# A change to a kernel

A Trainium2 kernel in Tile. Each change is traced through the code before it is run; then its result is given, and at the end why.

## The inputs

From the reference program:

~~~python
D_MODEL = 1024
BATCH = 1
SEQ = 512
DEPTH = 2
N_HEADS = 16
HEAD_DIM = 64
ATTN_WIDTH = N_HEADS * HEAD_DIM
DILATED_PATTERNS = ((128, 1), (512, 4), (2048, 16))
N_GROUPS = len(DILATED_PATTERNS)
FOX_Q_BLOCK = 128
ROT_DIM = HEAD_DIM // 4
ROPE_THETA = 500000.0
D_FF = -(-8 * D_MODEL // (3 * 256)) * 256
RMS_EPS = 1e-6
NEG_INF = -1e30
N_MIXERS = 2
N_A_LAYERS = (DEPTH + 1) // 2
N_B_LAYERS = DEPTH // 2
N_LRU = (DEPTH + 1) // 2
N_RET = DEPTH // 2
D_RNN = 3 * D_MODEL // 2
N_GATE_BLOCKS = 16
BLOCK_W = D_RNN // N_GATE_BLOCKS
CONV_W = 4
C_RG = 8.0
RET_HEADS = D_MODEL // 256
QK_HEAD = 256
V_HEAD = 2 * QK_HEAD
QK_DIM = RET_HEADS * QK_HEAD
V_DIM = RET_HEADS * V_HEAD
CHUNK = 128
ROPE_BASE = 10000.0
GN_EPS = 1e-5
_drawn_inputs = setup_inputs
def setup_inputs(seed=0):
    out = dict(first_inputs(seed))
    for name, value in second_inputs(seed + 1).items():
        if name != "x":
            out[name + "_2"] = value
    return out
def setup_inputs(seed=0):
    import zlib
    import numpy as np
    out = dict(_drawn_inputs(seed))
    spreads = {}
    factors = {'a_norm': 3.685, 'b_norm': 3.298, 'lru_b_a_2': 8.0, 'lru_b_x_2': 7.492}
    for name, (base, spread) in spreads.items():
        noise = np.random.default_rng([zlib.crc32(name.encode()), seed]).standard_normal(out[name].shape)
        drawn = base * np.exp(spread * noise) if base else spread * noise
        out[name] = __import__('jax').numpy.asarray(drawn.astype(out[name].dtype))
    for name, factor in factors.items():
        out[name] = (out[name] * factor).astype(out[name].dtype)
    return out
~~~

## The kernel

This version passes the check below.

~~~python
import math
from contextlib import ExitStack, contextmanager
import numpy as np
import concourse.bass as bass
import concourse.tile as tile
from concourse import bass_isa, mybir
from concourse._compat import with_exitstack
F32 = mybir.dt.float32
F32R = mybir.dt.float32r
AF = mybir.ActivationFunctionType
ALU = mybir.AluOpType
RED = bass_isa.ReduceOp
P = 128
S = 512
HALF = S // 2
D = 1024
KC = D // P
NPAIR = 8
NF = 22
DFF = NF * P
DRNN = 1536
NCH = DRNN // P
RMS_EPS = 1e-6
GN_EPS = 1e-5
NEG = -1e30
UNIT = 1024
_PAR = {}
_npar = 0
for _name, _n in (
    ("a_norm", 8), ("ffn0", 8), ("b_norm", 8), ("ffn1", 8), ("final", 8), ("pre0", 8),
    ("post0", 8), ("pre1", 8), ("post1", 8), ("conv_w", 48), ("conv_b", 12), ("b_a", 12),
    ("b_x", 12), ("lam", 12), ("b_f", 16),
):
    _PAR[_name] = (_npar, _n)
    _npar += _n
NPAR = _npar
_CST = {}
_ncst = 0
for _name, _n in (
    ("ident", 128), ("ones", 128), ("tri", 128), ("mask0", 384), ("mask1", 128), ("mask2", 128),
    ("foxmask", 512), ("rotc", 512), ("rots", 512), ("cos", 512), ("sin", 512), ("decay", 2048),
):
    _CST[_name] = (_ncst, _n)
    _ncst += _n
NCST = _ncst
NKEEP = 384
NUNITS = 352 + 12 + 16 + 8
PSB = {"mm": 3, "sc": 2, "pv": 2, "sm": 1}
CYCLE = ("mm", "sc", "pv", "mm", "sc", "pv", "mm")
@with_exitstack
def block_kernel(ctx: ExitStack, tc: tile.TileContext, xT, wall, par_d, cst_d, outT, rec):
    nc = tc.nc
    V, A, G, T = nc.vector, nc.scalar, nc.gpsimd, nc.tensor
    keep = ctx.enter_context(tc.tile_pool(name="keep", bufs=1))
    hp = ctx.enter_context(tc.tile_pool(name="hp", bufs=1))
    wp = ctx.enter_context(tc.tile_pool(name="wp", bufs=3))
    small = ctx.enter_context(tc.tile_pool(name="small", bufs=6))
    pp = ctx.enter_context(tc.tile_pool(name="pp", bufs=1, space=bass.MemoryType.PSUM))
    uid = [0]
    where = {}
    def nm(s):
        uid[0] += 1
        return f"{s}{uid[0]}"
    @contextmanager
    def room(name, **tags):
        with tc.tile_pool(name=name, bufs=1) as pool:
            was = {t: where.get(t) for t in tags}
            for t, n in tags.items():
                where[t] = (pool, n)
            yield
            where.update(was)
    def gen(tag, dt=F32, cols=S):
        pool, n = where[tag]
        return pool.tile([P, cols], dt, tag=tag, name=nm(tag), bufs=n)
    ctx.enter_context(room("base", x=16, t=5, c=4, n=4))
    turn = [0]
    def psum(tag="mm"):
        if tag == "any":
            turn[0] += 1
            tag = CYCLE[turn[0] % len(CYCLE)]
        return pp.tile([P, S], F32, tag=tag, name=nm("ps"), bufs=PSB[tag])
    def sm(n):
        return small.tile([P, n], F32, tag=f"sm{n}", name=nm("sm"))
    def f32(t):
        return t.bitcast(F32)
    units = {}
    wpos = [0]
    def issue(u, n=UNIT):
        if u in units or u >= NUNITS:
            return
        hi = wp.tile([P, UNIT], F32R, tag="wh", name=nm("wh"))
        lo = wp.tile([P, UNIT], F32R, tag="wl", name=nm("wl"))
        third = where.get("third") if u % 3 == 2 else None
        units[u] = (hi, lo)
        if third == "x":
            n = S
        elif not third:
            raw = wp.tile([P, UNIT], F32, tag="wr", name=nm("wr"), bufs=2)
        for c in range(0, UNIT, n):
            cs = slice(c, c + n)
            if third:
                raw = gen(third, cols=n)
            r = raw if third else raw[:, cs]
            nc.sync.dma_start(r, wall[u][:, cs])
            A.copy(hi[:, cs], r)
            V.tensor_tensor(lo[:, cs], r, f32(hi[:, cs]), ALU.subtract)
            yield
    def wget(spec, width=P):
        a = wpos[0]
        wpos[0] += width
        u, c = a // UNIT, a % UNIT
        assert c + width <= UNIT
        rec.append((a, width, spec))
        for n in range(3):
            for _ in issue(u + n):
                pass
        hi, lo = units[u]
        return hi[:, c : c + width], lo[:, c : c + width]
    def wblk(name, k, c0, width=P):
        return wget((name, k * P, c0), width)
    def mm3(o, w, x, start, stop):
        T.matmul(o, w[0], x[0], start=start, stop=False)
        T.matmul(o, w[0], x[1], start=False, stop=False)
        T.matmul(o, w[1], x[0], start=False, stop=stop)
    def proj(name, c0, xs, tag="any", o=None, tok=None):
        first = o is None
        if first:
            o = psum(tag)
        n = len(xs)
        for k in range(n):
            w = wblk(name, k, c0)
            if tok is None:
                mm3(o, w, xs[k], k == 0, k == n - 1)
            else:
                ts_ = slice(tok * HALF, (tok + 1) * HALF)
                mm3(o[:, ts_], w, [x[:, ts_] for x in xs[k]], k == 0 and first, k == n - 1 and not first)
        return o
    cst = keep.tile([P, NKEEP], F32, tag="cst", name="cst")
    par = keep.tile([P, NPAR], F32, tag="par", name="par")
    def C(name):
        o, n = _CST[name]
        return cst[:, o : o + n]
    def pcol(name, i):
        o, _ = _PAR[name]
        return par[:, o + i : o + i + 1]
    ident, ones = C("ident"), C("ones")
    h = [hp.tile([P, S], F32, tag=f"h{k}", name=f"h{k}") for k in range(KC)]
    one = keep.tile([P, 1], F32, tag="one", name="one")
    V.memset(one, 1.0)
    A.sqrt(one, one)
    first = issue(0, S)
    next(first)
    nc.sync.dma_start(par, par_d)
    for k in range(KC):
        if k == 4:
            next(first)
        nc.sync.dma_start(h[k], xT[k * P : (k + 1) * P, :])
    list(issue(1))
    def load_const(name, i=0, tag="c", cols=S, q=nc.gpsimd):
        o, _ = _CST[name]
        t = gen(tag, cols=cols)
        q.dma_start(t, cst_d[:, o + i * S : o + i * S + cols])
        return t
    nc.sync.dma_start(cst, cst_d[:, :NKEEP])
    def split(src, gcol, tag):
        hi = gen(tag, F32R)
        lo = gen(tag, F32R)
        split_to((hi, lo), src, gcol)
        return hi, lo
    made = [None]
    def last_act():
        return made[0].ins
    def split_to(parts, src, gcol, sl=slice(None)):
        hi, lo, src = parts[0][:, sl], parts[1][:, sl], src[:, sl]
        if gcol is None:
            A.copy(hi, src)
            V.tensor_tensor(lo, src, f32(hi), ALU.subtract)
        else:
            made[0] = A.activation(hi, src, AF.Copy, scale=gcol)
            V.scalar_tensor_tensor(lo, src, gcol, f32(hi), ALU.mult, ALU.subtract)
    class SumSq:
        def __init__(self, n=S, eng=G):
            self.acc, self.n, self.eng = None, n, eng
        def add(self, src, scale=None, last=False):
            sq = gen("n")[:, : self.n]
            if scale is None:
                A.activation(sq, src, AF.Square)
            else:
                A.activation(sq, src, AF.Square, scale=scale)
            if self.acc is None:
                self.acc = sq
            elif last:
                self.acc = self.acc, sq
            else:
                self.eng.tensor_tensor(self.acc, self.acc, sq, ALU.add)
    def colsums(accs, perm=False):
        o = psum("sm")
        ls, n = [], 0
        for parts in accs:
            parts = parts if isinstance(parts, tuple) else (parts,)
            for a in parts:
                m = a.shape[1] // P
                ls += [(n + t, a[:, t * P : (t + 1) * P]) for t in range(m)]
                if perm:
                    v = a.rearrange("p (l c) -> p c l", c=4)
                    ls += [(n + 4 + c, v[:, c, :]) for c in range(4)]
            n += m + (4 if perm else 0)
        for i, (t, l) in enumerate(ls):
            T.matmul(o[:, t : t + 1], l, ones[:, 0:1], start=(i == 0), stop=(i == len(ls) - 1), skip_group_check=True)
        return o[:, :n]
    def rsqrt_cols(v, n):
        s = sm(8)[:, :n]
        A.sqrt(s, v)
        r = sm(8)[:, :n]
        V.reciprocal(r, s)
        t = sm(8)[:, :n]
        V.tensor_tensor(t, r, r, ALU.mult)
        V.tensor_tensor(t, t, v, ALU.mult)
        V.tensor_scalar(t, t, -0.5, 1.5, ALU.mult, ALU.add)
        r2 = small.tile([P, 8], F32, tag="rc", name=nm("rc"))[:, :n]
        V.tensor_tensor(r2, r, t, ALU.mult)
        return r2
    def bcast(rc, rb):
        n = rb.shape[1] // P
        dg = gen("n")
        for t in range(n):
            V.tensor_scalar(dg[:, t * P : (t + 1) * P], ident, rc[:, t : t + 1], None, ALU.mult)
        o = psum("sm")
        T.matmul(o[:, : n * P], ones, dg[:, : n * P], start=True, stop=True)
        A.copy(rb, o[:, : n * P])
        return rb
    class Factor:
        def __init__(self, acc, n, eps, perm=False, rb=None, tag="c"):
            self.args = acc, n, eps, perm
            self.rb, self.tag = rb, tag
        def one(self):
            acc, n, eps, perm = self.args
            o = colsums([acc], perm)
            m = o.shape[1]
            v = sm(8)[:, :m]
            V.tensor_scalar(v, o, 1.0 / n, eps, ALU.mult, ALU.add)
            self.rc = rsqrt_cols(v, m)
            return self
        def two(self):
            if self.rb is None:
                self.rb = gen(self.tag)
            bcast(self.rc, self.rb)
            return self
    xs = []
    ss = SumSq(eng=V)
    for k in range(KC):
        xs.append(split(h[k], pcol("a_norm", k), "x"))
    with tc.issue_after(last_act()):
        for k in range(KC):
            ss.add(h[k])
    fac = Factor(ss.acc, D, RMS_EPS, perm=True)
    rotc, rots = load_const("rotc", q=nc.sync), load_const("rots", q=nc.sync)
    shuf = [8 + i for i in range(8)] + list(range(8)) + list(range(16, 32))
    def pv_(t):
        return t.rearrange("p (l c) -> p c l", c=4)
    def cv_(t):
        return t.rearrange("p (c l) -> p c l", c=4)
    def rot_evac(o, permuted):
        a, b = gen("t"), gen("t")
        V.tensor_tensor(a, o, rotc, ALU.mult)
        V.stream_shuffle(b, o, shuf)
        G.tensor_tensor(b, b, rots, ALU.mult)
        q = gen("q")
        if permuted:
            V.tensor_tensor(cv_(q), pv_(a), pv_(b), ALU.add)
        else:
            V.tensor_tensor(q, a, b, ALU.add)
        return q
    def v_tile(tag, n, ws, order, rcol):
        vt = gen(tag, cols=4 * n * 192)
        v4 = vt.rearrange("p (t q x) -> p t q x", t=4, x=192)
        for t in range(4):
            G.memset(v4[:, t, :, 64:128], 1.0)
        po = [psum(), psum()]
        for k in range(KC):
            w = wget((ws, k), 256)
            for t in range(4):
                l = [(pv_(x)[:, t, :] if order else x[:, t * P : (t + 1) * P]) for x in xs[k]]
                mm3(po[t // 2][:, (t % 2) * 256 : (t % 2 + 1) * 256], l, w, k == 0 and t % 2 == 0, k == KC - 1 and t % 2 == 1)
        for t in range(4):
            src = po[t // 2][:, (t % 2) * 256 : (t % 2 + 1) * 256].rearrange("p (q e d) -> p q e d", q=n, e=2)
            dst = v4[:, t].rearrange("p q (e d) -> p q e d", e=3)[:, :, 0:3:2, :]
            A.activation(dst, src, AF.Copy, scale=rcol(t))
        return v4
    def finish(pvps):
        rd, ov = gen("u"), gen("u")
        A.copy(rd[0:64], pvps[0][64:128])
        A.copy(rd[64:128], pvps[1][0:64])
        V.reciprocal(rd, rd)
        V.tensor_tensor(ov[0:64], pvps[0][0:64], rd[0:64], ALU.mult)
        V.tensor_tensor(ov[64:128], pvps[1][64:128], rd[64:128], ALU.mult)
        return ov
    def resid(m, o, gname, ss, xs):
        V.tensor_tensor(h[m], o, h[m], ALU.add)
        if xs is not None:
            xs.append(split(h[m], pcol(gname, m), "x"))
            ss.add(h[m])
    def out_part(name, ys, k0, k1, gname=None, ss=None, xs=None):
        for m in range(KC):
            o = psum()
            for k in range(k0, k1):
                mm3(o, wblk(name, k, m * P), ys[k], k == k0, k == k1 - 1)
            resid(m, o, gname, ss, xs)
    room1 = room("p1", o=12, q=10, v0=2, v1=2, s=2, u=5, mk=1)
    room1.__enter__()
    mk = load_const("mask0", tag="mk", cols=640, q=nc.sync)
    mask0, mask1, mask2 = mk[:, :384], mk[:, 384:512], mk[:, 512:640]
    ovT = []
    v0 = None
    W4 = (64, 64, 64, 32)
    def qk_proj(p):
        out = {}
        for g in (1, 2, 0):
            tq, tk = {1: ("mm", "mm"), 2: ("mm", "sc"), 0: ("sc", "pv")}[g] if p == 0 else ("mm", "mm")
            q = proj("a_w_in", g * 3072 + p * P, xs, tq)
            if p == 0 and g == 1:
                fac.one()
            k = proj("a_w_in", g * 3072 + 1024 + p * P, xs, tk)
            if p == 0 and g == 1:
                fac.two()
                V.tensor_tensor(rotc, rotc, fac.rb, ALU.mult)
                V.tensor_tensor(rots, rots, fac.rb, ALU.mult)
            out[g] = rot_evac(q, True), rot_evac(k, g > 0)
        return out
    def scores(qk):
        ps_ = []
        for hh in range(2):
            r = slice(64 * hh, 64 * hh + 64)
            s = gen("s", cols=1920)
            s1, s2, sa, sb = s[:, 0:512], s[:, 512:1024], s[:, 1024:1536], s[:, 1536:1920]
            for g, dst, mk in ((1, s1, mask1), (2, s2, mask2)):
                o = psum("sc")
                q, k = qk[g]
                for c in range(4):
                    cs = slice(c * P, (c + 1) * P)
                    T.matmul(o[:, cs], k[r, cs], q[r, cs], start=(c == 0), stop=(c == 3), skip_group_check=True)
                V.scalar_tensor_tensor(
                    dst.rearrange("p (c l) -> p c l", c=4), cv_(o), 0.125,
                    mk.unsqueeze(1).to_broadcast([P, 4, P]), ALU.mult, ALU.add)
            q0, k0 = qk[0]
            qv = cv_(q0)
            oa, ob = psum("sc"), psum("sc")
            for j in range(4):
                o, c0 = ((oa, 0), (oa, 256), (ob, 0), (ob, 256))[j]
                w = W4[j]
                T.matmul(o[:, c0 : c0 + 4 * w].rearrange("p (c l) -> p c l", c=4), k0[r, j * P : (j + 1) * P],
                         qv[r, :, 32 * j : 32 * j + w], start=(j % 2 == 0), stop=(j % 2 == 1), skip_group_check=True)
            V.scalar_tensor_tensor(
                sa.rearrange("p (j x) -> p j x", j=2), oa.rearrange("p (j x) -> p j x", j=2), 0.125,
                mask0[:, :256].unsqueeze(1).to_broadcast([P, 2, 256]), ALU.mult, ALU.add)
            V.scalar_tensor_tensor(sb, ob[:, :384], 0.125, mask0, ALU.mult, ALU.add)
            mx = gen("u")
            V.tensor_tensor(mx, s1, s2, ALU.max)
            mv = cv_(mx)
            sj = [s[:, 1024 + 256 * j : 1024 + 256 * j + 4 * W4[j]].rearrange("p (c l) -> p c l", c=4) for j in range(4)]
            for j in range(4):
                m_ = mv[:, :, 32 * j : 32 * j + W4[j]]
                V.tensor_tensor(m_, m_, sj[j], ALU.max)
            mb = gen("u")
            G.partition_all_reduce(mb, mx, P, RED.max)
            sv = s[:, 0:1024].rearrange("p (g x) -> p g x", g=2)
            V.tensor_tensor(sv, sv, mb.unsqueeze(1).to_broadcast([P, 2, S]), ALU.subtract)
            mbv = cv_(mb)
            for j in range(4):
                V.tensor_tensor(sj[j], sj[j], mbv[:, :, 32 * j : 32 * j + W4[j]], ALU.subtract)
            A.activation(s[:, :1920], s[:, :1920], AF.Exp)
            ps_.append((s1, s2, sj))
        return ps_
    def weigh(p, ps_, v0, v1):
        pvps = []
        for hh in range(2):
            s1, s2, sj = ps_[hh]
            vs_ = slice(64 * hh, 64 * hh + 128)
            pvp = psum("pv")
            for g, src in ((1, s1), (2, s2)):
                for c in range(4):
                    cs = slice(c * P, (c + 1) * P)
                    T.matmul(pvp[:, cs], v1[:, c, g - 1, vs_], src[:, cs], start=(g == 1 and c == 0), stop=False, skip_group_check=True)
            pvv = cv_(pvp)
            for j in range(4):
                T.matmul(pvv[:, :, 32 * j : 32 * j + W4[j]], v0[:, j, p % 2, vs_], sj[j], start=False, stop=(j == 3), skip_group_check=True)
            pvps.append(pvp)
        ov = finish(pvps)
        hi, lo = gen("o", F32R), gen("o", F32R)
        A.copy(pv_(hi), cv_(ov))
        V.tensor_tensor(pv_(lo), cv_(ov), pv_(f32(hi)), ALU.subtract)
        ovT.append((hi, lo))
    todo = None
    for p in range(NPAIR):
        qk = qk_proj(p)
        if todo:
            weigh(*todo)
        if p == 5:
            out_part("a_w_out", ovT, 0, 3)
        ps_ = scores(qk)
        v1 = v_tile("v1", 2, ("v12", p), True, lambda t: fac.rc[:, 4 + t : 5 + t])
        if p % 2 == 0:
            v0 = v_tile("v0", 2, ("v0", p), False, lambda t: fac.rc[:, t : t + 1])
        todo = p, ps_, v0, v1
    weigh(*todo)
    out_part("a_w_out", ovT, 3, 6)
    ss0, nxs = SumSq(), []
    out_part("a_w_out", ovT, 6, 8, "ffn0", ss0, nxs)
    xs = nxs
    room1.__exit__(None, None, None)
    def ffn(i, ss, xs, after):
        fac = Factor(ss.acc, D, RMS_EPS)
        with room(f"f{i}", a=28, wr3=1):
            for half in range(2):
                act = []
                for f in range(half * 11, half * 11 + 11):
                    og = proj(f"gu{i}", f * P, xs)
                    if f == 0:
                        fac.one()
                    ou = proj(f"gu{i}", DFF + f * P, xs)
                    if f == 0:
                        rb = fac.two().rb
                    gs, us = gen("t"), gen("t")
                    V.tensor_tensor(gs, og, rb, ALU.mult)
                    A.activation(gs, gs, AF.Silu)
                    V.tensor_tensor(us, ou, rb, ALU.mult)
                    V.tensor_tensor(us, us, gs, ALU.mult)
                    act.append(split(us, None, "a"))
                for m in range(KC):
                    o = psum("any")
                    for k in range(11):
                        mm3(o, wblk(f"down{i}", half * 11 + k, m * P), act[k], k == 0, k == 10)
                    V.tensor_tensor(h[m], o, h[m], ALU.add)
                    if half == 1:
                        after(m)
    ss, nxs = SumSq(), []
    def after0(m):
        nxs.append(split(h[m], pcol("b_norm", m), "x"))
        ss.add(h[m])
    ffn(0, ss0, xs, after0)
    xs = nxs
    zps = psum("sc")
    wz = wget(("z",), P)
    wpos[0] += UNIT - P
    for k in range(KC):
        cs = slice(16 * k, 16 * k + 16)
        mm3(zps[:16, :], [w[:, cs] for w in wz], xs[k], k == 0, k == KC - 1)
    qk0 = proj("b_w_in", 0, xs, "mm"), proj("b_w_in", 1024, xs, "mm")
    fac = Factor(ss.acc, D, RMS_EPS).one()
    rc = fac.rc
    z16 = gen("t")[:16]
    A.copy(z16, zps[:16])
    zt = psum("sc")
    for t in range(4):
        T.transpose(zt[:, 16 * t : 16 * t + 16], z16[:, t * P : (t + 1) * P], ident[:16, :16])
    z = sm(64)
    b_f = par[:, _PAR["b_f"][0] : _PAR["b_f"][0] + 16]
    for t in range(4):
        cs = slice(16 * t, 16 * t + 16)
        V.scalar_tensor_tensor(z[:, cs], zt[:, cs], rc[:, t : t + 1], b_f, ALU.mult, ALU.add)
    def log1p_exp_negabs(z, u, w, t):
        V.tensor_scalar(u, z, -1.0, None, ALU.mult)
        V.tensor_tensor(u, u, z, ALU.min)
        A.activation(u, u, AF.Exp)
        V.tensor_scalar(w, u, 2.0, None, ALU.add)
        V.reciprocal(t, w)
        V.tensor_tensor(w, u, t, ALU.mult)
        V.tensor_tensor(t, w, w, ALU.mult)
        V.tensor_scalar(u, t, 1.0 / 15, None, ALU.mult)
        for n in (13, 11, 9, 7, 5, 3):
            V.scalar_tensor_tensor(u, u, 1.0 / n, t, ALU.add, ALU.mult)
        V.scalar_tensor_tensor(u, u, 1.0, w, ALU.add, ALU.mult)
        V.tensor_scalar(u, u, 2.0, None, ALU.mult)
    nlf, w_, t_ = sm(64), sm(64), sm(64)
    log1p_exp_negabs(z, nlf, w_, t_)
    V.tensor_scalar(z, z, 0.0, None, ALU.min)
    V.tensor_tensor(nlf, nlf, z, ALU.subtract)
    cps = psum("sc")
    for t in range(4):
        cs = slice(16 * t, 16 * t + 16)
        for u in range(t + 1):
            T.matmul(cps[:, cs], C("tri") if u == t else ones, nlf[:, 16 * u : 16 * u + 16], start=(t == 0 and u == 0),
                     stop=(t == 3 and u == 3), skip_group_check=True)
    ncol = keep.tile([P, 64], F32, tag="ncol", name="ncol")
    V.tensor_copy(ncol, cps[:, :64])
    rb = fac.two().rb
    rb8 = gen("c")
    scaled = V.tensor_scalar(rb8, rb, 0.125, None, ALU.mult)
    with tc.issue_after(scaled.ins):
        fin = keep.tile([P, 16], F32, tag="fin", name="fin")
        gF, gF0 = fin[:, 0:8], fin[:, 8:16]
        o1, o2 = _PAR["final"][0], _PAR["pre0"][0]
        V.tensor_copy(gF, par[:, o1 : o1 + 8])
        V.tensor_tensor(gF0, par[:, o1 : o1 + 8], par[:, o2 : o2 + 8], ALU.mult)
        lo_ = _PAR["lam"][0]
        lam = par[:, lo_ : lo_ + 12]
        c8 = keep.tile([P, 12], F32, tag="c8", name="c8")
        nc8 = keep.tile([P, 12], F32, tag="nc8", name="nc8")
        w12, t12 = sm(12), sm(12)
        log1p_exp_negabs(lam, c8, w12, t12)
        V.tensor_scalar(t12, lam, -1.0, 0.0, ALU.mult, ALU.max)
        V.tensor_tensor(c8, c8, t12, ALU.add)
        V.tensor_scalar(c8, c8, 8.0, None, ALU.mult)
        V.tensor_scalar(nc8, c8, -1.0, None, ALU.mult)
    room2 = room("p2", o=16, q=5, v0=2, s=6, u=5, fm=1)
    room2.__enter__()
    foxmask = load_const("foxmask", tag="fm")
    ovT = []
    JO = (0, 512, 896, 1152, 1280)
    def fox_qk(p):
        qo, ko = qk0 if p == 0 else (proj("b_w_in", p * P, xs, "mm"), proj("b_w_in", 1024 + p * P, xs, "mm"))
        q, k = gen("q"), gen("q")
        V.tensor_tensor(q, qo, rb8, ALU.mult)
        V.tensor_tensor(k, ko, rb, ALU.mult)
        return q, k
    def fox_scores(p, q, k):
        ps_ = []
        for hh in range(2):
            r = slice(64 * hh, 64 * hh + 64)
            hd = 2 * p + hh
            s = gen("s", cols=1280)
            sj = [s[:, JO[j] : JO[j + 1]] for j in range(4)]
            for js in ((0,), (1,), (2, 3)):
                o = psum("sc")
                for j in js:
                    c0 = 256 if j == 3 else 0
                    T.matmul(o[:, c0 : c0 + S - P * j], k[r, j * P : (j + 1) * P], q[r, j * P :],
                             start=(j < 3), stop=(j != 2), skip_group_check=True)
                for j in js:
                    c0, n = (256 if j == 3 else 0), S - P * j
                    V.scalar_tensor_tensor(sj[j], o[:, c0 : c0 + n], ncol[:, 16 * j + hd : 16 * j + hd + 1], foxmask[:, :n], ALU.add, ALU.add)
            mx = gen("u")
            G.tensor_copy(mx[:, :P], sj[0][:, :P])
            V.tensor_tensor(mx[:, P:], sj[0][:, P:], sj[1], ALU.max)
            for j in (2, 3):
                V.tensor_tensor(mx[:, j * P :], mx[:, j * P :], sj[j], ALU.max)
            mb = gen("u")
            G.partition_all_reduce(mb, mx, P, RED.max)
            for j in range(4):
                V.tensor_tensor(sj[j], sj[j], mb[:, j * P :], ALU.subtract)
            A.activation(s, s, AF.Exp)
            ps_.append(sj)
        return ps_
    def fox_weigh(p, ps_, v0):
        pvps = []
        for hh in range(2):
            sj = ps_[hh]
            pvp = psum("pv")
            for j in range(4):
                T.matmul(pvp[:, j * P :], v0[:, j, p % 2, 64 * hh : 64 * hh + 128], sj[j], start=(j == 0), stop=(j == 3), skip_group_check=True)
            pvps.append(pvp)
        ovT.append(split(finish(pvps), None, "o"))
    todo = []
    for p in range(NPAIR):
        qk = fox_qk(p)
        if len(todo) == 2:
            fox_weigh(*todo.pop(0))
        ps_ = fox_scores(p, *qk)
        if p % 2 == 0:
            v0 = v_tile("v0", 2, ("vb", p), False, lambda t: rc[:, t : t + 1])
        todo.append((p, ps_, v0))
    fox_weigh(*todo[0])
    fox_weigh(*todo[1])
    out_part("b_w_out", ovT, 0, 5)
    ss1, nxs = SumSq(), []
    out_part("b_w_out", ovT, 5, 8, "ffn1", ss1, nxs)
    xs = nxs
    room2.__exit__(None, None, None)
    ss, ss2, nxs = SumSq(), SumSq(), []
    def after1(m):
        nxs.append(split(h[m], gF0[:, m : m + 1], "x"))
        ss.add(h[m])
        ss2.add(h[m], gF[:, m : m + 1])
    ffn(1, ss1, xs, after1)
    xs = nxs
    lru_o = [proj("lru_in", 0, xs)]
    co = colsums([ss.acc, ss2.acc])
    v = sm(8)
    V.tensor_scalar(v, co[:, :8], 1.0 / D, None, ALU.mult)
    v1 = sm(8)[:, :4]
    V.tensor_scalar(v1, v[:, :4], RMS_EPS, None, ALU.add)
    r1 = rsqrt_cols(v1, 4)
    v2 = sm(8)[:, :4]
    V.tensor_tensor(v2, r1, r1, ALU.mult)
    V.tensor_tensor(v2, v2, v[:, 4:8], ALU.mult)
    V.tensor_scalar(v2, v2, RMS_EPS, None, ALU.add)
    r2 = rsqrt_cols(v2, 4)
    V.tensor_tensor(r2, r2, r1, ALU.mult)
    lru_o.append(proj("lru_in", P, xs))
    r12 = bcast(r2, gen("c"))
    xb = [None] * NCH
    xsp = [None] * NCH
    hs = [None] * NCH
    def lru_x(j):
        o = lru_o[j] if j < 2 else proj("lru_in", j * P, xs)
        t = gen("t")
        V.tensor_tensor(t, o, r12, ALU.mult)
        y = gen("y")
        A.activation(y, t, AF.Identity, scale=pcol("conv_w", 36 + j), bias=pcol("conv_b", j))
        for i in (1, 2):
            V.scalar_tensor_tensor(y[:, i:], t[:, : S - i], pcol("conv_w", (3 - i) * 12 + j), y[:, i:], ALU.mult, ALU.add)
        G.tensor_scalar(t, t, pcol("conv_w", j), None, ALU.mult)
        G.tensor_tensor(y[:, 3:], t[:, : S - 3], y[:, 3:], ALU.add)
        xb[j] = y
        xsp[j] = split(y, None, "xs")
    WIN = ((0, 1), (0, 1, 2), (1, 2))
    last = [None]
    def tabled(*args, **kw):
        if last[0] is None:
            last[0] = A.activation(*args, **kw)
        else:
            with tc.issue_after(last[0].ins):
                last[0] = A.activation(*args, **kw)
    def lru_gates(q):
        rs, is_ = [], []
        for g, bias in (("wa", "b_a"), ("wx", "b_x")):
            for a in range(3):
                o = psum("any")
                for n, b in enumerate(WIN[a]):
                    mm3(o, wget((g, 3 * q + b, 3 * q + a)), xsp[3 * q + b], n == 0, n == len(WIN[a]) - 1)
                t = gen("ri")
                tabled(t, o, AF.Sigmoid, bias=pcol(bias, 3 * q + a))
                (rs if g == "wa" else is_).append(t)
        for a in range(3):
            j = 3 * q + a
            G.tensor_tensor(is_[a], is_[a], xb[j], ALU.mult)
        als, ths = [], []
        for a in range(3):
            j = 3 * q + a
            al, th = gen("ri"), gen("hs")
            tabled(al, rs[a], AF.Exp, scale=nc8[:, j : j + 1])
            tabled(th, rs[a], AF.Tanh, scale=c8[:, j : j + 1])
            a2 = rs[a]
            A.activation(a2, al, AF.Square)
            V.scalar_tensor_tensor(th, a2, 1.0, th, ALU.add, ALU.mult)
            als.append(al)
            ths.append(th)
        for a in range(3):
            tabled(ths[a], ths[a], AF.Sqrt)
        for a in range(3):
            V.tensor_tensor(ths[a], ths[a], is_[a], ALU.mult)
            V.tensor_tensor_scan(ths[a], als[a], ths[a], 0.0, ALU.mult, ALU.add)
            hs[3 * q + a] = ths[a]
    room3 = room("p3", hs=12, wr3=1)
    room3.__enter__()
    where["third"] = "wr3"
    gate = []
    def lru_gate(j, tag="t"):
        o = proj("lru_in", DRNN + j * P, xs)
        t = gen(tag)
        V.tensor_tensor(t, o, r12, ALU.mult)
        return t
    room3g = room("p3g", g=4)
    room3g.__enter__()
    with room("p3a", y=6, xs=12, ri=9):
        for q in range(5):
            if q < 4:
                for j in range(3 * q, 3 * q + 3):
                    lru_x(j)
            if q > 0:
                gate.append(lru_gate(q - 1, "g"))
            if q > 0:
                lru_gates(q - 1)
    room3b = room("p3b", ys=24)
    room3b.__enter__()
    ys = []
    r1b = bcast(r1, gen("c"))
    for j in range(NCH):
        t = gate[j] if j < len(gate) else lru_gate(j)
        if 0 < j <= KC:
            m = j - 1
            V.scalar_tensor_tensor(h[m], h[m], gF[:, m : m + 1], r1b, ALU.mult, ALU.mult)
        tabled(t, t, AF.Silu)
        G.tensor_tensor(t, t, hs[j], ALU.mult)
        ys.append(split(t, None, "ys"))
    def post_proj(name, gname, ys, tok, new, mid):
        ss = SumSq(HALF)
        ts_ = slice(tok * HALF, (tok + 1) * HALF)
        os = []
        for m in range(KC):
            if m == 2:
                mid()
            o = psum("any")
            n = len(ys)
            for k in range(n):
                mm3(o[:, :HALF], wblk(name, k, m * P), [y[:, ts_] for y in ys[k]], k == 0, k == n - 1)
            os.append(new())
            ss.add(o[:, :HALF], last=(m == KC - 1))
            A.activation(os[m], o[:, :HALF], AF.Copy, scale=pcol(gname, m))
        return os, Factor(ss.acc, D, RMS_EPS, rb=gen("n")[:, :HALF])
    xs = []
    rb, rcs = gen("c"), []
    def lru_resid(tok, os, fac):
        ts_ = slice(tok * HALF, (tok + 1) * HALF)
        rp = fac.one().two().rb
        yield
        ss = SumSq(HALF)
        for m in range(KC):
            (G if m % 2 else V).tensor_tensor(os[m], os[m], rp, ALU.mult)
            V.tensor_tensor(h[m][:, ts_], h[m][:, ts_], os[m], ALU.add)
            if tok == 0:
                xs.append((gen("x", F32R), gen("x", F32R)))
            split_to(xs[m], h[m], pcol("pre1", m), ts_)
            ss.add(h[m][:, ts_], last=(m == KC - 1))
            yield
        f = Factor(ss.acc, D, RMS_EPS, rb=rb[:, ts_]).one().two()
        rcs.extend([f.rc[:, 0:1], f.rc[:, 1:2]])
    pair = []
    def new_os():
        if not pair:
            t = gen("t")
            pair.extend((t[:, :HALF], t[:, HALF:]))
        return pair.pop(0)
    first = post_proj("lru_out", "post0", ys, 0, new_os, lambda: None)
    second = post_proj("lru_out", "post0", ys, 1, new_os, lambda: list(lru_resid(0, *first)))
    room3b.__exit__(None, None, None)
    where["third"] = None
    room3g.__exit__(None, None, None)
    room3.__exit__(None, None, None)
    cosr, sinr = load_const("cos"), load_const("sin")
    def rot_half(o1, o2):
        a, b = gen("t"), gen("t")
        V.tensor_tensor(a, o1, cosr, ALU.mult)
        V.tensor_tensor(b, o1, sinr, ALU.mult)
        c, d = gen("t"), gen("t")
        V.tensor_tensor(c, o2, sinr, ALU.mult)
        V.tensor_tensor(d, o2, cosr, ALU.mult)
        G.tensor_tensor(a, a, c, ALU.subtract)
        G.tensor_tensor(d, d, b, ALU.add)
        return split(a, None, "q"), split(d, None, "q")
    def v_part(hd, vps, ts_):
        for kk in range(KC):
            w = wblk("ret_in", kk, 2048 + hd * 512, 512)
            for t in ts_:
                l = [x[:, t * P : (t + 1) * P] for x in xs[kk]]
                mm3(vps[t], l, w, kk == 0, kk == KC - 1)
    room4 = room("p4", y1=16)
    room4.__enter__()
    room4a = room("p4a", q=11, v=9, sc=8, dec=1)
    room4a.__enter__()
    y1 = []
    vs, dec = [None] * 4, None
    def ret_v(hd, vps, ts_):
        v_part(hd, vps, ts_)
        for t in ts_:
            vs[t] = split(vps[t], rcs[t], "v")
    def ret_qk(hd):
        cq = (hd * 256, hd * 256 + P, 1024 + hd * 256, 1024 + hd * 256 + P)
        if hd > 0:
            q = rot_half(proj("ret_in", cq[0], xs, "mm"), proj("ret_in", cq[1], xs, "mm"))
            return q, rot_half(proj("ret_in", cq[2], xs, "mm"), proj("ret_in", cq[3], xs, "mm"))
        ret_v(0, [psum("pv"), psum("pv")], (0, 1))
        steps = lru_resid(1, *second)
        next(steps)
        qo = [psum(x) for x in ("mm", "mm", "mm", "sc")]
        for tok in range(2):
            sl = slice(tok * HALF, (tok + 1) * HALF)
            for i, c in enumerate(cq):
                for k in range(KC):
                    mm3(qo[i][:, sl], wblk("ret_in", k, c), [x[:, sl] for x in xs[k]], k == 0 and tok == 0, k == KC - 1 and tok == 1)
                if tok == 0:
                    next(steps), next(steps)
            for _ in steps:
                pass
        V.tensor_tensor(cosr, cosr, rb, ALU.mult)
        V.tensor_tensor(sinr, sinr, rb, ALU.mult)
        return rot_half(qo[0], qo[1]), rot_half(qo[2], qo[3])
    def ret_scores(qs, ks, dec):
        sc = []
        for j in range(4):
            n = S - P * j
            o = psum("sc")
            for c in range(2):
                mm3(o[:, :n], [x[:, j * P : (j + 1) * P] for x in ks[c]], [x[:, j * P :] for x in qs[c]], c == 0, c == 1)
            t = gen("t")
            V.tensor_tensor(t[:, :n], o[:, :n], dec[:, :n], ALU.mult)
            parts = gen("sc", F32R), gen("sc", F32R)
            split_to(parts, t, None, slice(0, n))
            sc.append([x[:, :n] for x in parts])
        return sc
    def ret_out(sc):
        os = []
        for e in range(4):
            o = psum("pv")
            for j in range(4):
                mm3(o[:, j * P :], [x[:, e * P : (e + 1) * P] for x in vs[j]], sc[j], j == 0, j == 3)
            t = gen("y1")
            A.copy(t, o)
            os.append(t)
        acc = gen("n")
        G.tensor_tensor(acc, os[0], os[1], ALU.add)
        V.tensor_tensor(acc, acc, os[2], ALU.add)
        V.tensor_tensor(acc, acc, os[3], ALU.add)
        return os, acc
    def ret_mean(os, acc):
        mo = psum("sm")
        T.matmul(mo, ones, acc, start=True, stop=True)
        ss = SumSq()
        for e in range(4):
            V.scalar_tensor_tensor(os[e], mo, -1.0 / 512, os[e], ALU.mult, ALU.add)
            ss.add(os[e])
        return Factor(ss.acc, 512, GN_EPS, tag="n")
    def ret_norm(os, f):
        gb = f.two().rb
        for e in range(4):
            V.tensor_tensor(os[e], os[e], gb, ALU.mult)
        y1.extend(os)
    sc = None
    for hd in range(5):
        if hd < 4:
            qs, ks = ret_qk(hd)
            dec = load_const("decay", hd, "dec")
        if hd > 0:
            os, acc = ret_out(sc)
        if hd < 4:
            if hd == 0:
                ret_v(0, [None, None, psum("mm"), psum("sc")], (2, 3))
            else:
                vps = [psum(x) for x in ("mm", "mm", "mm", "sc")]
                v_part(hd, vps, range(4))
                f = ret_mean(os, acc)
                for t in range(4):
                    vs[t] = split(vps[t], rcs[t], "v")
                f.one()
            sc = ret_scores(qs, ks, dec)
            if hd > 0:
                ret_norm(os, f)
    room4a.__exit__(None, None, None)
    room4b = room("p4b", ys=32)
    room4b.__enter__()
    f = None
    ys = []
    for i in range(16):
        o = proj("ret_in", 4096 + i * P, xs)
        if i == 0:
            f = ret_mean(os, acc)
        elif i == 1:
            f.one()
        elif i == 2:
            ret_norm(os, f)
        t = gen("t")
        V.tensor_tensor(t, o, rb, ALU.mult)
        A.activation(t, t, AF.Silu)
        G.tensor_tensor(t, t, y1[i], ALU.mult)
        ys.append(split(t, None, "ys"))
    def put(tok, os, fac):
        ts_ = slice(tok * HALF, (tok + 1) * HALF)
        rp = fac.one().two().rb
        with tc.manual_schedule(engines={V.engine, G.engine}):
            for m in range(KC):
                E = G if m in (2, 5) else V
                E.tensor_tensor(os[m], os[m], rp, ALU.mult)
                E.tensor_tensor(os[m], os[m], h[m][:, ts_], ALU.add)
                nc.sync.dma_start(outT[m * P : (m + 1) * P, ts_], os[m])
    new_os = lambda: gen("y1")[:, :HALF]
    where["third"] = "x"
    first = post_proj("ret_out", "post1", ys, 0, new_os, lambda: None)
    second = post_proj("ret_out", "post1", ys, 1, new_os, lambda: put(0, *first))
    put(1, *second)
    room4b.__exit__(None, None, None)
    room4.__exit__(None, None, None)
    assert (wpos[0] + UNIT - 1) // UNIT == NUNITS, wpos[0] / UNIT
def _constants():
    f = np.float32
    out = np.zeros((P, NCST), f)
    def put(name, a):
        o, n = _CST[name]
        out[:, o : o + n] = a
    put("ident", np.eye(P, dtype=f))
    put("ones", np.ones((P, P), f))
    put("tri", np.triu(np.ones((P, P), f)))
    kk = np.arange(P)[:, None]
    c, l = np.divmod(np.arange(256), 64)
    d = (4 * l + c)[None, :] - kk
    m64 = np.where((d >= 0) & (d <= 128), 0.0, NEG).astype(f)
    c, l = np.divmod(np.arange(128), 32)
    d = (4 * l + c)[None, :] - kk
    m32 = np.where((d >= 0) & (d <= 128), 0.0, NEG).astype(f)
    put("mask0", np.concatenate([m64, m32], 1))
    d = np.arange(P)[None, :] - kk
    put("mask1", np.where(d >= 0, 0.0, NEG).astype(f))
    put("mask2", np.where((d >= 0) & (d % 4 == 0), 0.0, NEG).astype(f))
    put("foxmask", np.where(np.arange(S)[None, :] - kk >= 0, 0.0, NEG).astype(f))
    pos = np.arange(S, dtype=f)
    inv = f(500000.0) ** (-np.arange(8, dtype=f) * f(2.0) / f(16))
    ang = pos[None, :] * inv[:, None].astype(f)
    rc, rs = np.ones((64, S), f), np.zeros((64, S), f)
    rc[0:8] = rc[8:16] = np.cos(ang)
    rs[0:8] = -np.sin(ang)
    rs[8:16] = np.sin(ang)
    put("rotc", np.concatenate([rc, rc]))
    put("rots", np.concatenate([rs, rs]))
    inv = f(10000.0) ** (-np.arange(0, 256, 2, dtype=f) / f(256))
    ang = pos[None, :] * inv[:, None].astype(f)
    put("cos", np.cos(ang))
    put("sin", np.sin(ang))
    d = (np.arange(S)[None, :] - kk).astype(np.float64)
    dec = []
    for hd in range(4):
        lg = np.float64(np.log(f(1.0) - f(2.0) ** f(-5.0 - hd)))
        dec.append((np.where(d >= 0, np.exp(np.maximum(d, 0) * lg), 0.0) / 16).astype(f))
    put("decay", np.concatenate(dec, 1))
    return out
def _pack_stream(rec, W):
    out = np.zeros((NUNITS, P, UNIT), np.float32)
    for a, width, spec in rec:
        u, c = divmod(a, UNIT)
        dst = out[u, :, c : c + width]
        if isinstance(spec[0], tuple):
            (kind, p), k = spec
            rows = slice(k * P, (k + 1) * P)
            if kind == "v12":
                for g in (1, 2):
                    c0 = g * 3072 + 2048 + p * P
                    dst[:, (g - 1) * P : g * P] = W["a_w_in"][rows, c0 : c0 + P]
            else:
                c0 = 2048 + p * P
                dst[:] = W["a_w_in" if kind == "v0" else "b_w_in"][rows, c0 : c0 + 256]
        elif spec[0] in ("wa", "wx"):
            w = W[spec[0]]
            r0, c0 = spec[1] * P, spec[2] * P
            for n in range(16):
                b0, b1 = 96 * n, 96 * n + 96
                ra, rb = max(b0, r0), min(b1, r0 + P)
                ca, cb = max(b0, c0), min(b1, c0 + P)
                if ra < rb and ca < cb:
                    dst[ra - r0 : rb - r0, ca - c0 : cb - c0] = w[n, ra - b0 : rb - b0, ca - b0 : cb - b0]
        elif spec[0] == "z":
            w = W["b_w_in"]
            for k in range(KC):
                dst[:, 16 * k : 16 * k + 16] = w[k * P : (k + 1) * P, 3072:3088]
        else:
            _, r0, c0 = spec
            dst[:] = W[spec[0]][r0 : r0 + P, c0 : c0 + width]
    return out
def _pack_params(i):
    out = np.zeros((P, NPAR), np.float32)
    def put(name, v):
        o, n = _PAR[name]
        out[:, o : o + n] = np.asarray(v).reshape(n, P).T
    put("a_norm", i["a_norm"][0])
    put("ffn0", i["ffn_norm"][0])
    put("b_norm", i["b_norm"][0])
    put("ffn1", i["ffn_norm"][1])
    put("final", i["final_norm"])
    put("pre0", i["norm_pre_2"][0])
    put("post0", i["norm_post_2"][0])
    put("pre1", i["norm_pre_2"][1])
    put("post1", i["norm_post_2"][1])
    put("conv_w", i["lru_conv_w_2"][0])
    put("conv_b", i["lru_conv_b_2"][0])
    put("b_a", i["lru_b_a_2"][0])
    put("b_x", i["lru_b_x_2"][0])
    put("lam", i["lru_lambda_2"][0])
    out[:, _PAR["b_f"][0] : _PAR["b_f"][0] + 16] = i["b_f"][0][None, :]
    return out
def kernel(**inputs):
    import concourse.bacc as _bacc
    from concourse.bass_utils import run_bass_kernel_spmd as _run
    i = {k: np.asarray(v) for k, v in inputs.items()}
    W = {
        "a_w_in": i["a_w_in"][0], "a_w_out": i["a_w_out"][0],
        "b_w_in": i["b_w_in"][0], "b_w_out": i["b_w_out"][0],
        "gu0": i["ffn_w_gu"][0], "gu1": i["ffn_w_gu"][1],
        "down0": i["ffn_w_down"][0], "down1": i["ffn_w_down"][1],
        "lru_in": i["lru_w_in_2"][0], "lru_out": i["lru_w_out_2"][0],
        "wa": i["lru_w_a_2"][0], "wx": i["lru_w_x_2"][0],
        "ret_in": i["ret_w_in_2"][0], "ret_out": i["ret_w_out_2"][0],
    }
    nc = _bacc.Bacc("TRN2", target_bir_lowering=False, num_devices=1)
    def din(name, shape):
        return nc.dram_tensor(name, shape, F32, kind="ExternalInput").ap()
    xT = din("in_x_dram", (D, S))
    wall = din("in_w_dram", (NUNITS, P, UNIT))
    par = din("in_par_dram", (P, NPAR))
    cst = din("in_cst_dram", (P, NCST))
    outT = nc.dram_tensor("out_0_dram", (D, S), F32, kind="ExternalOutput").ap()
    rec = []
    with tile.TileContext(nc, schedule_with_timeline_sim=True) as tc:
        block_kernel(tc, xT, wall, par, cst, outT, rec)
    arrays = {
        "in_x_dram": np.ascontiguousarray(i["x"][0].T),
        "in_w_dram": _pack_stream(rec, W),
        "in_par_dram": _pack_params(i),
        "in_cst_dram": _constants(),
    }
    r = _run(nc, [arrays], core_ids=[0])
    got = np.asarray(r.results[0]["out_0_dram"])
    return np.ascontiguousarray(got.T)[None]
~~~

## The check

Each version is built for the chip and then run in the instruction-level simulator with its race detector on. The run must end, and the outputs must be finite and agree with the reference within bounds. A version can fail by a data race, a semaphore race, a deadlock, NaN or inf, wrong values, a read of memory that it has not written, or a refusal by the build. The simulator fills memory that was never written with NaN and refuses most reads of bytes that still belong to an earlier tile. Tile gives a tile its slot at its first write; tiles of one tag take their slots in the order in which the code first writes them, while other ready work may be reordered; a deadlock over slots is found when the kernel is built.

## Change 1, to the kernel above

~~~diff
--- before.py
+++ after.py
@@ -162,6 +162,8 @@
         q.dma_start(t, cst_d[:, o + i * S : o + i * S + cols])
         return t
     nc.sync.dma_start(cst, cst_d[:, :NKEEP])
+    ones_r = keep.tile([P, P], F32R, tag="ones_r", name="ones_r")
+    V.tensor_copy(ones_r, ones)
     def split(src, gcol, tag):
         hi = gen(tag, F32R)
         lo = gen(tag, F32R)
@@ -222,11 +224,16 @@
         return r2
     def bcast(rc, rb):
         n = rb.shape[1] // P
-        dg = gen("n")
-        for t in range(n):
-            V.tensor_scalar(dg[:, t * P : (t + 1) * P], ident, rc[:, t : t + 1], None, ALU.mult)
+        rh = small.tile([P, 8], F32R, tag="rh", name=nm("rh"), bufs=2)
+        rl = sm(8)
+        V.tensor_copy(rh[:, :n], rc[:, :n])
+        V.tensor_tensor(rl[:, :n], rc[:, :n], f32(rh[:, :n]), ALU.subtract)
         o = psum("sm")
-        T.matmul(o[:, : n * P], ones, dg[:, : n * P], start=True, stop=True)
+        for i, r in enumerate((f32(rh), rl)):
+            dg = gen("n", F32R)[:, : n * P]
+            V.tensor_tensor(dg.rearrange("p (t x) -> p t x", t=n), ident.unsqueeze(1).to_broadcast([P, n, P]),
+                            r[:, :n].unsqueeze(2).to_broadcast([P, n, P]), ALU.mult)
+            T.matmul(o[:, : n * P], ones_r, dg, start=(i == 0), stop=(i == 1))
         A.copy(rb, o[:, : n * P])
         return rb
     class Factor:
@@ -260,12 +267,12 @@
         return t.rearrange("p (l c) -> p c l", c=4)
     def cv_(t):
         return t.rearrange("p (c l) -> p c l", c=4)
-    def rot_evac(o, permuted):
+    def rot_evac(o, permuted, tag="q"):
         a, b = gen("t"), gen("t")
         V.tensor_tensor(a, o, rotc, ALU.mult)
         V.stream_shuffle(b, o, shuf)
         G.tensor_tensor(b, b, rots, ALU.mult)
-        q = gen("q")
+        q = gen(tag)
         if permuted:
             V.tensor_tensor(cv_(q), pv_(a), pv_(b), ALU.add)
         else:
@@ -295,6 +302,18 @@
         V.tensor_tensor(ov[0:64], pvps[0][0:64], rd[0:64], ALU.mult)
         V.tensor_tensor(ov[64:128], pvps[1][64:128], rd[64:128], ALU.mult)
         return ov
+    def stack(q, k):
+        ks, qs = [gen("q", F32R) for _ in range(2)], [gen("q", F32R) for _ in range(2)]
+        for hh in range(2):
+            r, r_ = slice(64 * hh, 64 * hh + 64), slice(64 - 64 * hh, 128 - 64 * hh)
+            A.copy(ks[hh][r], k[r])
+            V.tensor_tensor(ks[hh][r_], k[r], f32(ks[hh][r]), ALU.subtract)
+            A.copy(qs[hh][r], q[r])
+            A.copy(qs[hh][r_], q[r])
+        ql, qh = gen("q", F32R), gen("t", F32R)
+        A.copy(qh, q)
+        V.tensor_tensor(ql, q, f32(qh), ALU.subtract)
+        return ks, qs, ql
     def resid(m, o, gname, ss, xs):
         V.tensor_tensor(h[m], o, h[m], ALU.add)
         if xs is not None:
@@ -306,7 +325,7 @@
             for k in range(k0, k1):
                 mm3(o, wblk(name, k, m * P), ys[k], k == k0, k == k1 - 1)
             resid(m, o, gname, ss, xs)
-    room1 = room("p1", o=12, q=10, v0=2, v1=2, s=2, u=5, mk=1)
+    room1 = room("p1", o=16, q=10, kt=2, v0=1, v1=1, s=2, u=5, mk=1)
     room1.__enter__()
     mk = load_const("mask0", tag="mk", cols=640, q=nc.sync)
     mask0, mask1, mask2 = mk[:, :384], mk[:, 384:512], mk[:, 512:640]
@@ -325,7 +344,10 @@
                 fac.two()
                 V.tensor_tensor(rotc, rotc, fac.rb, ALU.mult)
                 V.tensor_tensor(rots, rots, fac.rb, ALU.mult)
-            out[g] = rot_evac(q, True), rot_evac(k, g > 0)
+            if g > 0:
+                out[g] = rot_evac(q, True), rot_evac(k, True)
+            else:
+                out[g] = stack(rot_evac(q, True, "kt"), rot_evac(k, False, "kt"))
         return out
     def scores(qk):
         ps_ = []
@@ -342,14 +364,15 @@
                 V.scalar_tensor_tensor(
                     dst.rearrange("p (c l) -> p c l", c=4), cv_(o), 0.125,
                     mk.unsqueeze(1).to_broadcast([P, 4, P]), ALU.mult, ALU.add)
-            q0, k0 = qk[0]
-            qv = cv_(q0)
+            ks, qs, ql = qk[0]
+            qv, lv = cv_(qs[hh]), cv_(ql)
             oa, ob = psum("sc"), psum("sc")
             for j in range(4):
                 o, c0 = ((oa, 0), (oa, 256), (ob, 0), (ob, 256))[j]
                 w = W4[j]
-                T.matmul(o[:, c0 : c0 + 4 * w].rearrange("p (c l) -> p c l", c=4), k0[r, j * P : (j + 1) * P],
-                         qv[r, :, 32 * j : 32 * j + w], start=(j % 2 == 0), stop=(j % 2 == 1), skip_group_check=True)
+                o_, kj, t_ = cv_(o[:, c0 : c0 + 4 * w]), slice(j * P, (j + 1) * P), slice(32 * j, 32 * j + w)
+                T.matmul(o_, ks[hh][:, kj], qv[:, :, t_], start=(j % 2 == 0), stop=False, skip_group_check=True)
+                T.matmul(o_, ks[hh][r, kj], lv[r, :, t_], start=False, stop=(j % 2 == 1), skip_group_check=True)
             V.scalar_tensor_tensor(
                 sa.rearrange("p (j x) -> p j x", j=2), oa.rearrange("p (j x) -> p j x", j=2), 0.125,
                 mask0[:, :256].unsqueeze(1).to_broadcast([P, 2, 256]), ALU.mult, ALU.add)
@@ -395,17 +418,15 @@
         qk = qk_proj(p)
         if todo:
             weigh(*todo)
-        if p == 5:
-            out_part("a_w_out", ovT, 0, 3)
         ps_ = scores(qk)
         v1 = v_tile("v1", 2, ("v12", p), True, lambda t: fac.rc[:, 4 + t : 5 + t])
         if p % 2 == 0:
             v0 = v_tile("v0", 2, ("v0", p), False, lambda t: fac.rc[:, t : t + 1])
         todo = p, ps_, v0, v1
     weigh(*todo)
-    out_part("a_w_out", ovT, 3, 6)
     ss0, nxs = SumSq(), []
-    out_part("a_w_out", ovT, 6, 8, "ffn0", ss0, nxs)
+    out_part("a_w_out", ovT, 0, 5)
+    out_part("a_w_out", ovT, 5, 8, "ffn0", ss0, nxs)
     xs = nxs
     room1.__exit__(None, None, None)
     def ffn(i, ss, xs, after):
@@ -509,11 +530,11 @@
     JO = (0, 512, 896, 1152, 1280)
     def fox_qk(p):
         qo, ko = qk0 if p == 0 else (proj("b_w_in", p * P, xs, "mm"), proj("b_w_in", 1024 + p * P, xs, "mm"))
-        q, k = gen("q"), gen("q")
+        q, k = gen("t"), gen("t")
         V.tensor_tensor(q, qo, rb8, ALU.mult)
         V.tensor_tensor(k, ko, rb, ALU.mult)
-        return q, k
-    def fox_scores(p, q, k):
+        return stack(q, k)
+    def fox_scores(p, ks, qs, ql):
         ps_ = []
         for hh in range(2):
             r = slice(64 * hh, 64 * hh + 64)
@@ -524,8 +545,9 @@
                 o = psum("sc")
                 for j in js:
                     c0 = 256 if j == 3 else 0
-                    T.matmul(o[:, c0 : c0 + S - P * j], k[r, j * P : (j + 1) * P], q[r, j * P :],
-                             start=(j < 3), stop=(j != 2), skip_group_check=True)
+                    o_, kj = o[:, c0 : c0 + S - P * j], slice(j * P, (j + 1) * P)
+                    T.matmul(o_, ks[hh][:, kj], qs[hh][:, j * P :], start=(j < 3), stop=False, skip_group_check=True)
+                    T.matmul(o_, ks[hh][r, kj], ql[r, j * P :], start=False, stop=(j != 2), skip_group_check=True)
                 for j in js:
                     c0, n = (256 if j == 3 else 0), S - P * j
                     V.scalar_tensor_tensor(sj[j], o[:, c0 : c0 + n], ncol[:, 16 * j + hd : 16 * j + hd + 1], foxmask[:, :n], ALU.add, ALU.add)
@@ -847,11 +869,13 @@
         ts_ = slice(tok * HALF, (tok + 1) * HALF)
         rp = fac.one().two().rb
         with tc.manual_schedule(engines={V.engine, G.engine}):
-            for m in range(KC):
-                E = G if m in (2, 5) else V
-                E.tensor_tensor(os[m], os[m], rp, ALU.mult)
-                E.tensor_tensor(os[m], os[m], h[m][:, ts_], ALU.add)
-                nc.sync.dma_start(outT[m * P : (m + 1) * P, ts_], os[m])
+            for E, ms in ((V, (0, 1, 2, 3, 4)), (G, (5, 6, 7))):
+                for m, m1 in zip((None,) + ms, ms + (None,)):
+                    if m1 is not None:
+                        E.tensor_tensor(os[m1], os[m1], rp, ALU.mult)
+                    if m is not None:
+                        E.tensor_tensor(os[m], os[m], h[m][:, ts_], ALU.add)
+                        nc.sync.dma_start(outT[m * P : (m + 1) * P, ts_], os[m])
     new_os = lambda: gen("y1")[:, :HALF]
     where["third"] = "x"
     first = post_proj("ret_out", "post1", ys, 0, new_os, lambda: None)
~~~

### Trace

1. Hunks in order.
- `ones_r`: new [P,128] F32R tile in `keep`, 512 B.
- `bcast`: new `rh` (tag `rh`, 2 bufs) and `rl` (`sm8`), two `n` tiles in place of one, two F32R matmuls into one `sm` bank.
- `rot_evac`: takes a tag.
- `stack`: five `q` tiles and one `t`.
- `room1`: `o` 12→16, `kt=2`, `v0` and `v1` 2→1.
- `qk_proj`/`scores`: group 0 goes through `stack`, two matmuls per j.
- Output projection: split 0–3, 3–6, 6–8 becomes 0–5, 5–8, after the loop.
- `fox_qk`/`fox_scores`: the same stacking, `q=5` unchanged.
- `put`: rows 0–4 on V, 5–7 on G, software-pipelined.

2. Space. Tiles rounded to 32 B: `keep` 1536+736+32+512+256+64+64+64 = 3264; `hp` 16384; `wp` 12288+12288+8192 = 32768; `small` 192+192+1536+384+64 = 2368; base 29·2048 = 59392. Sum 114176. `room1`: 32768+20480+4096+6144+6144+15360+10240+2560 = 97792, total 211968. `room2`: 32768+10240+12288+30720+10240+2048 = 98304, total 212480. `room4`+`room4b`: 16·2048+32·2048 = 98304, again 212480. The Trainium skill's SBUF page gives 224−16, about 208 KiB usable, about 212,800 B. It fits with about 350 B left, tight but closed on the printed tiles.

3. `ones_r`: `V.tensor_copy(ones_r, ones)` follows `nc.sync.dma_start(cst, cst_d[:, :NKEEP])`; `ones` is columns 128–255 of `cst`, inside the 384 loaded. It is written before any `bcast`. Closed.

4. `bcast` values. `rh[:, :n]` is written, then `rl = rc - f32(rh)`; reads are `r[:, :n]`, so columns n..7, unwritten, are never read. With n=4, `dg` viewed [P,4,128] is ident[p,x]·r[p,t]; `ones_r.T @ dg` puts r[x,t] in column t·128+x of every partition, as before. Start is on i=0 and stop on i=1, so hi and lo add. For HALF, n=2 and the width is 256. Both inputs start at partition 0, so no quadrant mismatch. The n·P ≤ 512 columns are one bank. Closed.

5. Can two `dg` tiles starve `n=4`? The heaviest place is `post_proj` tok 1 calling `lru_resid(0)` at m=2. Live: the first half's `acc` and last square, the second half's `acc` and one square: four. `fac.one()` reads the first two in `colsums` and frees them; the G add frees the extra square. Then `dg0`, `dg1` are written, and `rb` only at `A.copy(rb, ...)` after both matmuls. `dg1` can even reuse `dg0`'s slot, because the first matmul depends only on `dg0` and the `sm` bank. Later the second half's acc, `rp`, the new acc and a square make four, as before; `rp`'s last reader, the multiply for m=7, precedes the last square. In `ret_norm` the sums are already consumed by `f.one()`. No cycle.

6. `sm8` with 6 bufs gains `rl`. The longest-lived holder is `v` in the LRU factor: v, v1, s, r, t, v2 are six, and `v[:, 4:8]` is read before the next `rsqrt_cols`. No `bcast` falls between. Closed.

7. `stack` writes. For hh=0, r=0:64, r_=64:128; for hh=1 swapped. `A.copy(ks[hh][r], k[r])` then `V.tensor_tensor(ks[hh][r_], k[r], f32(ks[hh][r]), ALU.subtract)`: both SBUF inputs start in one quadrant, only the output is shifted. The VectorE page's held rule compares each input and the output with that memory's own earlier start quadrant, so an output elsewhere costs waiting; its hang clause needs two inputs in different quadrants. Both halves of each `qs` get the rounded q[r], so all 128 partitions of `ks` and `qs` are written before the full-height matmul.

8. Does the arithmetic match? The full matmul gives k_hi·q_hi + k_lo·q_hi. The second, `ks[hh][r, kj]` against `ql[r, ...]`, gives k_hi·q_lo. Only lo·lo is dropped, as in `mm3`. `qh` rounds the same q that `qs` does, so the residue is consistent. Values hold.

9. PSUM flags. Fox js=(2,3): j=2 starts at column 0, width 256, `start=True`, then accumulates with stop False; j=3 at column 256, width 128, start False: bits were cleared over the bank by j=2's start, so it overwrites, then its second matmul adds. Single j=0 or 1: start, then stop. Group 0: `oa` j=0 at 0–255, j=1 at 256–511; `ob` j=2 at 0–255, j=3 at 256–383, matching `ob[:, :384]`. `cv_` gives [P,4,w] against `qv[:, :, t_]` with w 64 or 32; j=3 ends at 96+32=128. Output patterns are contiguous.

10. Row tiles in one bank? The PSUM page warns of two writes from different row tiles of one tiling mode. Each `sc` tile belongs to one hh, so its K=64 matmuls use one row tile only, and the K=128 ones span all rows; two live tiles never share a bank. The warned pair does not occur.

11. `q` slots. Pair p in `room1` takes 2+2+5=9 of 10. Pair 1's first q takes slot 10; later ones need pair 0's freed by `scores(0)`, which was traced earlier and needs nothing from pair 1. Through p=7 the same. In `room2` 5 of 5: `fox_scores(p)` precedes `fox_qk(p+1)`. `kt=2` is read in `stack` at once. `t=5` sees a, b, a, b, qh in phase 1 and q, k, qh in fox, all short-lived. No cycle.

12. `v0=1`, `v1=1`: `weigh(*todo)` for p−1 is traced before `v_tile("v1", ...)` of p. `v0` written at p=2 follows `weigh` of p=1, its last reader. The G memsets wait on those matmuls, which need the earlier all-reduces already on G. Closed.

13. `o=16`: eight pairs, all held until after the loop, 16 slots. Weight stream: 5·8·128 = 5120 is 5 units, 3·8·128 is 3 units; 8 in total, as 3+3+2 before, so alignment and `NUNITS` stand. `h` receives k 0–4 then 5–7, each pair once, and the last pass does the split.

14. `put`: V runs mult 0; mult 1, add 0; ... mult 4, add 3; add 4. G does likewise for 5–7. Each m is multiplied before it is added, stored after, and all eight rows appear once. `rp`, `os` and `h` are SBUF, legal for G.

15. Weighing: no step left a failure. The riskiest access is the full-height read of `ks[hh][:, kj]`, closed by the `ks[hh][r_]` subtract that fills the other half. The remaining doubt is the roughly 350 B of room and any builder rule for F32R at K=64 from partition 64, on which the Trainium skill does not say. The forecast is a pass.

Verdict before the run: it passes the check (chance of passing: 83 in 100).

### Result

The version passed the check.

## Why change 1 passed

A near version deadlocked:

~~~text
DeadlockException: Deadlock detected!
Tile v1194_1132 (needed by I-1133, InstMemset from kernel.py::286) is waiting for a slot of tag 'v1' of pool 'p1' (bufs=1); all of that tag's slots are held by v1108_535.
Tile v0280_1729 (needed by I-1730, InstMemset from kernel.py::286) is waiting for a slot of tag 'v0' of pool 'p1' (bufs=1); all of that tag's slots are held by v0117_654.
Tile kt87_439 (needed by I-440, InstTensorTensor from kernel.py::280) is waiting for a slot of tag 'kt' of pool 'p1' (bufs=1); all of that tag's slots are held by kt84_432.
[cut]
~~~

From that version to this one:

~~~diff
--- before.py
+++ after.py
@@ -45,5 +45,4 @@
 NCST = _ncst
 NKEEP = 384
-POOLSUB = 1
 NUNITS = 352 + 12 + 16 + 8
 PSB = {"mm": 3, "sc": 2, "pv": 2, "sm": 1}
@@ -327,5 +326,5 @@
                 mm3(o, wblk(name, k, m * P), ys[k], k == k0, k == k1 - 1)
             resid(m, o, gname, ss, xs)
-    room1 = room("p1", o=16, q=11, kt=1, v0=1, v1=1, s=2, u=5, mk=1)
+    room1 = room("p1", o=16, q=10, kt=2, v0=1, v1=1, s=2, u=5, mk=1)
     room1.__enter__()
     mk = load_const("mask0", tag="mk", cols=640, q=nc.sync)
@@ -561,5 +560,5 @@
             G.partition_all_reduce(mb, mx, P, RED.max)
             for j in range(4):
-                (G if j < POOLSUB else V).tensor_tensor(sj[j], sj[j], mb[:, j * P :], ALU.subtract)
+                V.tensor_tensor(sj[j], sj[j], mb[:, j * P :], ALU.subtract)
             A.activation(s, s, AF.Exp)
             ps_.append(sj)
~~~

The place most easily broken is the staging of group 0: `out[g] = stack(rot_evac(q, True, "kt"), rot_evac(k, False, "kt"))`. Python evaluates both arguments first, so the code writes the q tile and then the k tile of tag `kt` before any read in `stack`. `kt=2` gives each its own slot.

The near version had `kt=1`. Its message says kt87_439, needed by I-440 (an InstTensorTensor), waits for the slot held by kt84_432. kt84 is the rotated q and kt87 the rotated k: `nm` numbers tiles in the order of the `gen` calls, and only the `a` and `b` of the second `rot_evac` fall between the two. The slot of q is free only after `A.copy(qs[hh][r], q[r])` and the later reads. Of the `q` tiles of `stack`, however, the code first writes `ks[0]`, by `A.copy(ks[hh][r], k[r])`, which needs k. The stated rule that tiles of one tag are first written in code order puts `qs` behind `ks[0]`, so q waits for k and k for q's slot. The eleventh `q` slot could not help, and the `POOLSUB` lines touch only `fox_scores`, which writes no `kt` tile.

The lines waiting on `v1` and `v0` are likely downstream: both still have one buffer in the passing version, where `weigh(*todo)` is traced before the next `v_tile`. That deadlock is found at build, so no program reached a chip.

The trace in hindsight. The forecast was right. Steps 5, 6 and 11 to 13 decide the slots, but the one that mattered got a clause: step 11's "`kt=2` is read in `stack` at once" does not say that both tiles must be live together, nor that `ks[0]` precedes `qs`. Step 15 ranked the `ks` fill as riskiest instead.

Step 5 is false in "the first matmul depends only on `dg0` and the `sm` bank": it also reads `ones_r`, written long before, so the slot conclusion stands.

The byte totals recount: 114176, 211968 and 212480, leaving about 350 B. The pass settles step 15's doubts about room and about F32R at K=64 from partition 64 for the build and simulator; no run on a chip is shown.

To carry over. When a change stages two operands in one new pool tag and a helper then reads both, count the tiles live together, and follow the first-write order of the helper's output tags to see whether the first can be released before the second exists.
